# Rotated MoBA keys transposed by VectorE 32×32 squares and a DRAM round trip, in place of PE transposes through PSUM

A Trainium2 kernel in raw Bass, reviewed for correctness before it was run.

## The reference

~~~python
import jax, jax.numpy as jnp
from jax import lax
import numpy as np
D_MODEL = 1024
BATCH = 1
SEQ = 256
DEPTH = 1
D_MIX = D_MODEL
GLA_HEADS = 4
GLA_HEAD_V = (D_MIX // 2) // GLA_HEADS
GLA_HEAD_K = GLA_HEAD_V // 2
GLA_GATE_RANK = 16
GLA_GATE_TAU = 16.0
GLA_CHUNK = 64
MOBA_HEADS = 4
MOBA_HEAD_DIM = (D_MIX - GLA_HEADS * GLA_HEAD_V) // MOBA_HEADS
MOBA_BLOCK = 256
MOBA_TOPK = 3
MOBA_QUERY_GROUP = 8
ROPE_THETA = 10000.0
D_FF = -(-8 * D_MODEL // (3 * 256)) * 256
EPS = 1e-6
GLA_QK = GLA_HEADS * GLA_HEAD_K
GLA_V = GLA_HEADS * GLA_HEAD_V
MOBA_W = MOBA_HEADS * MOBA_HEAD_DIM
IN_SIZES = (GLA_QK, GLA_QK, GLA_V, GLA_V, GLA_GATE_RANK, MOBA_W, MOBA_W, MOBA_W)
IN_OFFSETS = tuple(int(o) for o in np.cumsum((0,) + IN_SIZES))
D_IN_PROJ = IN_OFFSETS[-1]
kernel_name = "hymba_gla_moba_hybrid_block"
def rms_norm(x, gain):
    xf = x.astype(jnp.float32)
    y = xf * lax.rsqrt(jnp.mean(xf * xf, axis=-1, keepdims=True) + EPS)
    return (y * gain.astype(jnp.float32)).astype(x.dtype)
def rotary(x, positions):
    half = x.shape[-1] // 2
    inv_freq = jnp.power(ROPE_THETA, -jnp.arange(half, dtype=jnp.float32) / half)
    ang = positions.astype(jnp.float32)[:, :, None] * inv_freq
    cos = jnp.cos(ang)[:, None]
    sin = jnp.sin(ang)[:, None]
    xf = x.astype(jnp.float32)
    x1, x2 = xf[..., :half], xf[..., half:]
    return jnp.concatenate([x1 * cos - x2 * sin, x2 * cos + x1 * sin], axis=-1).astype(x.dtype)
def gla_chunked(q, k, v, log_a):
    B, H, S, dk = q.shape
    dv = v.shape[-1]
    nc = S // GLA_CHUNK
    rs = lambda t: t.reshape(B, H, nc, GLA_CHUNK, t.shape[-1])
    q = rs(q) * (dk ** -0.5)
    k = rs(k)
    v = rs(v)
    b = jnp.cumsum(rs(log_a), axis=3)
    b_last = b[:, :, :, -1:, :]
    q_dec = q * jnp.exp(b)
    k_inv = k * jnp.exp(-b)
    causal = jnp.tril(jnp.ones((GLA_CHUNK, GLA_CHUNK), dtype=bool))
    a = jnp.where(causal, jnp.einsum('bhncd,bhnsd->bhncs', q_dec, k_inv), 0.0)
    o_intra = jnp.einsum('bhncs,bhnsv->bhncv', a, v)
    k_to_end = k * jnp.exp(b_last - b)
    u = jnp.einsum('bhncd,bhncv->bhndv', k_to_end, v)
    chunk_decay = jnp.exp(b_last[:, :, :, 0, :])
    def step(state, inp):
        d, u_c = inp
        return d[..., None] * state + u_c, state
    _, s_prev = lax.scan(step, jnp.zeros((B, H, dk, dv), jnp.float32),
                         (jnp.moveaxis(chunk_decay, 2, 0), jnp.moveaxis(u, 2, 0)))
    s_prev = jnp.moveaxis(s_prev, 0, 2)
    o_inter = jnp.einsum('bhncd,bhndv->bhncv', q_dec, s_prev)
    return (o_intra + o_inter).reshape(B, H, S, dv)
def moba_attention(q, k, v):
    B, H, S, dh = q.shape
    nb = -(-S // MOBA_BLOCK)
    s_pad = nb * MOBA_BLOCK
    pad = ((0, 0), (0, 0), (0, s_pad - S), (0, 0))
    q_p, k_p, v_p = jnp.pad(q, pad), jnp.pad(k, pad), jnp.pad(v, pad)
    kb = k_p.reshape(B, H, nb, MOBA_BLOCK, dh)
    vb = v_p.reshape(B, H, nb, MOBA_BLOCK, dh)
    k_mean = jnp.mean(kb.astype(jnp.float32), axis=3)
    gate = jnp.einsum('bhsd,bhnd->bhsn', q_p.astype(jnp.float32), k_mean)
    q_blk = jnp.arange(s_pad) // MOBA_BLOCK
    past = jnp.arange(nb)[None, :] < q_blk[:, None]
    gate = jnp.where(past, gate, -jnp.inf)
    top = min(MOBA_TOPK, nb)
    _, sel = lax.top_k(gate, top)
    sel_valid = sel < q_blk[None, None, :, None]
    scale = dh ** -0.5
    bi = jnp.arange(B)[:, None, None, None]
    hi = jnp.arange(H)[None, :, None, None]
    G = MOBA_QUERY_GROUP
    def group(gi):
        start = gi * G
        qg = lax.dynamic_slice_in_dim(q_p, start, G, axis=2)
        selg = lax.dynamic_slice_in_dim(sel, start, G, axis=2)
        validg = lax.dynamic_slice_in_dim(sel_valid, start, G, axis=2)
        k_sel = kb[bi, hi, selg]
        v_sel = vb[bi, hi, selg]
        s_sel = jnp.einsum('bhgd,bhgnkd->bhgnk', qg, k_sel).astype(jnp.float32) * scale
        s_sel = jnp.where(validg[..., None], s_sel, -jnp.inf).reshape(B, H, G, top * MOBA_BLOCK)
        own = start // MOBA_BLOCK
        k_own = lax.dynamic_slice_in_dim(k_p, own * MOBA_BLOCK, MOBA_BLOCK, axis=2)
        v_own = lax.dynamic_slice_in_dim(v_p, own * MOBA_BLOCK, MOBA_BLOCK, axis=2)
        s_own = jnp.einsum('bhgd,bhkd->bhgk', qg, k_own).astype(jnp.float32) * scale
        qpos = start + jnp.arange(G)
        kpos = own * MOBA_BLOCK + jnp.arange(MOBA_BLOCK)
        s_own = jnp.where(kpos[None, :] <= qpos[:, None], s_own, -jnp.inf)
        p = jax.nn.softmax(jnp.concatenate([s_sel, s_own], axis=-1), axis=-1)
        p_sel = p[..., :top * MOBA_BLOCK].reshape(B, H, G, top, MOBA_BLOCK).astype(v.dtype)
        p_own = p[..., top * MOBA_BLOCK:].astype(v.dtype)
        return (jnp.einsum('bhgnk,bhgnkd->bhgd', p_sel, v_sel)
                + jnp.einsum('bhgk,bhkd->bhgd', p_own, v_own))
    out = lax.map(group, jnp.arange(s_pad // G))
    out = jnp.transpose(out, (1, 2, 0, 3, 4)).reshape(B, H, s_pad, dh)
    return out[:, :, :S]
def setup_inputs(seed: int = 0) -> dict:
    key = jax.random.key(seed)
    ks = jax.random.split(key, 16)
    f32 = jnp.float32
    nrm = lambda k, shape, fan: jax.random.normal(k, shape, f32) * (fan ** -0.5)
    gain = lambda k, shape: 1.0 + 0.02 * jax.random.normal(k, shape, f32)
    x = jax.random.normal(ks[0], (BATCH, SEQ, D_MODEL), f32)
    offsets = jax.random.randint(ks[1], (BATCH, 1), 0, 1024, dtype=jnp.int32)
    positions = (offsets + jnp.arange(SEQ, dtype=jnp.int32)[None, :]).astype(jnp.int32)
    return {
        "x": x,
        "positions": positions,
        "norm1_gain": gain(ks[2], (DEPTH, D_MODEL)),
        "w_in": nrm(ks[3], (DEPTH, D_MODEL, D_IN_PROJ), D_MODEL),
        "w_gate_up": nrm(ks[4], (DEPTH, GLA_GATE_RANK, GLA_QK), GLA_GATE_RANK),
        "b_gate": 0.1 * jax.random.normal(ks[5], (DEPTH, GLA_QK), f32),
        "gla_out_gain": gain(ks[6], (DEPTH, GLA_HEAD_V)),
        "moba_out_gain": gain(ks[7], (DEPTH, MOBA_HEAD_DIM)),
        "w_out": nrm(ks[8], (DEPTH, D_MIX, D_MODEL), D_MIX),
        "norm2_gain": gain(ks[9], (DEPTH, D_MODEL)),
        "w_ffn_gate": nrm(ks[10], (DEPTH, D_MODEL, D_FF), D_MODEL),
        "w_ffn_up": nrm(ks[11], (DEPTH, D_MODEL, D_FF), D_MODEL),
        "w_ffn_down": nrm(ks[12], (DEPTH, D_FF, D_MODEL), D_FF),
        "final_norm_gain": gain(ks[13], (D_MODEL,)),
    }
def reference(x, positions, norm1_gain, w_in, w_gate_up, b_gate, gla_out_gain, moba_out_gain,
              w_out, norm2_gain, w_ffn_gate, w_ffn_up, w_ffn_down, final_norm_gain):
    B, S, _ = x.shape
    dt = x.dtype
    to_heads = lambda t, h: t.reshape(B, S, h, -1).transpose(0, 2, 1, 3)
    for l in range(DEPTH):
        h = rms_norm(x, norm1_gain[l])
        proj = h @ w_in[l]
        parts = [proj[..., IN_OFFSETS[i]:IN_OFFSETS[i + 1]] for i in range(len(IN_SIZES))]
        gq, gk, gv, gr, g_low, mq, mk, mv = parts
        gate_logit = (g_low @ w_gate_up[l] + b_gate[l]).astype(jnp.float32)
        log_a = jax.nn.log_sigmoid(gate_logit) / GLA_GATE_TAU
        o_gla = gla_chunked(to_heads(gq, GLA_HEADS).astype(jnp.float32),
                            to_heads(gk, GLA_HEADS).astype(jnp.float32),
                            to_heads(gv, GLA_HEADS).astype(jnp.float32),
                            to_heads(log_a, GLA_HEADS)).astype(dt)
        o_gla = rms_norm(o_gla.transpose(0, 2, 1, 3), gla_out_gain[l])
        o_gla = (o_gla * jax.nn.silu(gr.reshape(B, S, GLA_HEADS, GLA_HEAD_V))).reshape(B, S, GLA_V)
        q_m = rotary(to_heads(mq, MOBA_HEADS), positions)
        k_m = rotary(to_heads(mk, MOBA_HEADS), positions)
        o_moba = moba_attention(q_m, k_m, to_heads(mv, MOBA_HEADS))
        o_moba = rms_norm(o_moba.transpose(0, 2, 1, 3), moba_out_gain[l]).reshape(B, S, MOBA_W)
        x = x + jnp.concatenate([o_gla, o_moba], axis=-1) @ w_out[l]
        h = rms_norm(x, norm2_gain[l])
        x = x + (jax.nn.silu(h @ w_ffn_gate[l]) * (h @ w_ffn_up[l])) @ w_ffn_down[l]
    return rms_norm(x, final_norm_gain)
_drawn_inputs = setup_inputs
def setup_inputs(seed=0):
    import zlib
    import numpy as np
    out = dict(_drawn_inputs(seed))
    spreads = {}
    factors = {'b_gate': 3.565,
     'gla_out_gain': 7.518,
     'moba_out_gain': 4.533,
     'norm2_gain': 4.757,
     'final_norm_gain': 2.75}
    for name, (base, spread) in spreads.items():
        noise = np.random.default_rng([zlib.crc32(name.encode()), seed]).standard_normal(out[name].shape)
        drawn = base * np.exp(spread * noise) if base else spread * noise
        out[name] = __import__('jax').numpy.asarray(drawn.astype(out[name].dtype))
    for name, factor in factors.items():
        out[name] = (out[name] * factor).astype(out[name].dtype)
    return out
~~~

## The kernel before

This version passed the check below.

Parts that the change does not touch are left out, as marked.

~~~python
from contextlib import ExitStack
import numpy as np
import concourse.bass as bass
from concourse import mybir
P = 128
SEQ, D = 256, 1024
T = SEQ // P
KC = D // P
HEADS = 4
DV = 128
DK = 64
PAIRS = HEADS // 2
MID = P // 2
RANK = 16
TAU = 16.0
QK = HEADS * DK
W = HEADS * DV
HALF = DV // 2
D_FF = 2816
EPS = 1e-6
ROPE_THETA = 10000.0
GQK, GV, GR, LOW, MQ, MK, MV = np.cumsum([0, 2 * QK, W, W, RANK, W, W]).tolist()
BLOCKS = (GQK, MQ, MK, MV, GV, GR)
FF = 256
PHASES = D_FF // FF
UNIT = 2048
RAW, RING = 3, 6
IN_UNITS, OUT_UNITS = 2 * len(BLOCKS), 4
EARLY = 2
PHASE0 = IN_UNITS + OUT_UNITS
UNITS = PHASE0 + 3 * PHASES
LOOPED = (PHASES - 3) // 2
LOW_COPIES = [P, KC, P // (2 * RANK), RANK]
SCALE = float(DV) ** -0.5
GATE_UP_BANKS = ((0, 3), (2, 1))
SQUARE = 32
QUADS = P // SQUARE
TURNED, MOVED = (0, 1), (2, 3)
GLA_TILES = 4 * PAIRS + PAIRS
MOBA_TILES = T * HEADS
X2T_BANKS = (3, 2)
X3_PARTS = ((0, 0, 512), (0, 512, 1024), (1, 0, 512), (1, 512, 768), (1, 768, 1024))
LAST_BANKS = (2, 0)
ROOT_D = float(D) ** -0.5
OUT1_DVE = ((0, 384), (384, 704))
OUT1_ACT = (704, 1024)
MASKED = -3.0e38
PI_BELOW = float(np.nextafter(np.float32(np.pi), np.float32(0)))
MAGIC = 1.5 * 2.0 ** 23
NORM1_ROW, NORM2_ROW, GLA_ROW, MOBA_ROW, GAIN_ROWS = 0, KC, 2 * KC, 2 * KC + 1, 2 * KC + 2
TWO_PI_BITS, TWO_PI_SCALE = 0x6487ED5110B4611A62633145C, 96
# ... lines 52 to 63 left out
def build_block(nc, x, positions, norm1_gain, w_in, w_gate_up, b_gate, gla_out_gain, moba_out_gain,
                w_out, norm2_gain, w_ffn_gate, w_ffn_up, w_ffn_down, final_norm_gain, inv_freq, out):
    f32, f32r, i32 = mybir.dt.float32, mybir.dt.float32r, mybir.dt.int32
    ALU = mybir.AluOpType
    ACT = mybir.ActivationFunctionType
    AX = mybir.AxisListType
    with ExitStack() as ctx:
        def sb(name, shape, dt=f32):
            return ctx.enter_context(nc.sbuf_tensor(name, [P, *shape], dt))
        def sem(name):
            return ctx.enter_context(nc.semaphore(name))
        acc = ctx.enter_context(nc.psum_tensor("acc", [P, 4, 512], f32))
        aux = ctx.enter_context(nc.psum_tensor("aux", [P, 4, 512], f32))
# ... lines 77 to 118 left out
        reuse_c = sb("reuse_c", [1536])
        reuse_d = sb("reuse_d", [1024])
        reuse_e = sb("reuse_e", [2048])
        reuse_f = sb("reuse_f", [2048])
        gate_bias = mv[:, 0, W - QK:W]
        rot_tmp = mv[:, :, 0:HEADS * HALF].rearrange("p t (h d) -> p t h d", h=HEADS)
# ... lines 125 to 131 left out
        warm = w_lo[:, RING - 1, 0:SEQ]
        gain_rows = reuse_d[:, 0:P]
        other_rows = reuse_d[:, P:2 * P]
        gain_f = reuse_a[:, :]
        gqk = reuse_a[:, :].rearrange("p (t n) -> p t n", t=T)
# ... lines 137 to 143 left out
        q_cum, k_end = (reuse_c[:, 1024 + QK * i:1024 + QK * (i + 1)] for i in range(2))
        gla_rows = reuse_c[:, 0:GLA_TILES * P].rearrange("p (n c i) -> p c n i", c=QUADS, i=SQUARE)
        gla_squares = reuse_f[:, 0:GLA_TILES * P].rearrange("p (c n i) -> p c n i", c=QUADS, i=SQUARE)
        squares = reuse_c[:, 0:1024]
        silu_g = reuse_c[:, 0:512].rearrange("p (t n) -> p t n", t=T)
        hiddenT = reuse_c[:, 1024:1536]
        hidden = reuse_c[:, 512:1024].rearrange("p (t n) -> p t n", t=T)
        out_sb = reuse_e[:, :].rearrange("p (t n) -> p t n", t=T)
        gla_headsT = reuse_b[:, :].rearrange("p (t h s) -> p t h s", t=T, h=HEADS)
        head_squares_sb = reuse_c[:, 0:1024].rearrange("p (t c h i) -> p t c h i", t=T, c=QUADS, i=SQUARE)
        m_raw = reuse_d[:, :].rearrange("p (t h d) -> p t h d", t=T, h=HEADS)
        o_moba = m_raw
        m_flat = reuse_d[:, :].rearrange("p (t n) -> p t n", t=T)
        m_rot = reuse_e[:, :].rearrange("p (w t h d) -> p w t h d", w=2, t=T, h=HEADS)
        s_0 = reuse_e[:, 0:512].rearrange("p (h k) -> p h k", h=HEADS)
        s_1 = reuse_e[:, 512:1536].rearrange("p (h k) -> p h k", h=HEADS)
        m_columns = reuse_a[:, :].rearrange("p (c n i) -> p c n i", c=QUADS, i=SQUARE)
        mT_q = reuse_f[:, 0:1024].rearrange("p (t h s) -> p t h s", t=T, h=HEADS)
        mT_k = reuse_f[:, 1024:2048].rearrange("p (h s) -> p h s", h=HEADS)
        m_rows = reuse_e[:, 0:1024].rearrange("p (n c i) -> p c n i", c=QUADS, i=SQUARE)
        m_squares = reuse_c[:, 0:1024].rearrange("p (c n i) -> p c n i", c=QUADS, i=SQUARE)
        probT = reuse_f[:, 0:1536].rearrange("p (b h q) -> p b h q", b=3, h=HEADS)
        silu_r = reuse_f[:, 0:1024].rearrange("p (t h v) -> p t h v", t=T, h=HEADS)
        x2T_left = reuse_b[:, :].rearrange("p (t k s) -> p t k s", t=T, k=4)
        x2_squares = reuse_d[:, :].rearrange("p (t c k i) -> p t c k i", t=T, c=QUADS, i=SQUARE)
        ang, turns, turns_lo, sin_arg = (reuse_e[:, n * T * HALF:(n + 1) * T * HALF] for n in range(4))
        x_loaded = [sem(f"x_loaded_{t}") for t in range(T)]
        rows_loaded = sem("rows_loaded")
        norm1_loaded = sem("norm1_loaded")
        low_loaded = sem("low_loaded")
        bias_loaded = sem("bias_loaded")
        first_loaded = [sem(f"first_loaded_{n}") for n in range(4 * EARLY)]
        warm_built = sem("warm_built")
        row0_hi_ready = sem("row0_hi_ready")
# ... lines 178 to 214 left out
        block_ready = sem("block_ready")
        rotated = sem("rotated")
        lowT_ready = sem("lowT_ready")
        logits_in_psum = sem("logits_in_psum")
        logits_ready = sem("logits_ready")
        soft_ready = sem("soft_ready")
        log_a_ready = sem("log_a_ready")
        cum_in_psum = sem("cum_in_psum")
        cum_exp_ready = sem("cum_exp_ready")
        gla_ops_ready = sem("gla_ops_ready")
        gla_squares_ready = sem("gla_squares_ready")
        glaT_ready = sem("glaT_ready")
        m_squares_ready = sem("m_squares_ready")
        m_moved_out = sem("m_moved_out")
        m_columns_back = sem("m_columns_back")
        mT_q_ready = sem("mT_q_ready")
        mT_in_psum = sem("mT_in_psum")
        mT_by_act = sem("mT_by_act")
        mT_by_dve = sem("mT_by_dve")
        a_zeroed = sem("a_zeroed")
        a_in_psum = sem("a_in_psum")
        a_ready = sem("a_ready")
        scores_in_psum = sem("scores_in_psum")
        max_ready = sem("max_ready")
        probs_ready = sem("probs_ready")
        probT_in_psum = sem("probT_in_psum")
        probT_by_act = sem("probT_by_act")
        probT_by_dve = sem("probT_by_dve")
        moba_in_psum = sem("moba_in_psum")
        update_in_psum = sem("update_in_psum")
        states_ready = sem("states_ready")
        gla_in_psum = sem("gla_in_psum")
        sq_ready = sem("sq_ready")
        silu_r_ready = sem("silu_r_ready")
# ... lines 249 to 268 left out
        hiddenT_hi_ready = sem("hiddenT_hi_ready")
        hiddenT_lo_ready = sem("hiddenT_lo_ready")
        down_in_psum = sem("down_in_psum")
        x3_ready = sem("x3_ready")
        x3_sums_ready = sem("x3_sums_ready")
        gained = sem("gained")
        partial_in_psum = sem("partial_in_psum")
        partial_added = sem("partial_added")
        ms_first_ready = sem("ms_first_ready")
        ms_ready = sem("ms_ready")
        out0_left_ready = sem("out0_left_ready")
        out0_right_ready = sem("out0_right_ready")
        out1_by_dve = sem("out1_by_dve")
        out1_right_ready = sem("out1_right_ready")
        m_moves = nc.dram_tensor("m_moves", (P, QUADS, MOBA_TILES * SQUARE), f32).ap()
        block = ctx.enter_context(nc.Block())
        @block.sync
        def _(sp):
            def load_first(n):
                sp.dma_start(raw[:, n // 4, (n % 4) * 512:(n % 4 + 1) * 512],
                             w_in[0, n * P:(n + 1) * P, BLOCKS[0]:BLOCKS[0] + 512]).then_inc(first_loaded[n], 16)
            for t in range(T):
                sp.dma_start(x_sb[:, t, :], x[0, t * P:(t + 1) * P, :]).then_inc(x_loaded[t], 16)
            for n in range(KC):
                load_first(n)
            def load_unit(slot, parts):
                for dst, src in parts:
                    sp.dma_start(dst, src).then_inc(raw_loaded[slot], 16)
            def rows_unit(slot, w, row, n_rows, col, width):
                buf = raw[:, slot, :].rearrange("p (k n) -> p k n", k=n_rows)
                half = n_rows // 2
# ... lines 300 to 302 left out
            def gate_up_unit(slot, j, h):
                buf = raw[:, slot, :].rearrange("p (k w n) -> p k w n", k=4, w=2)
                rows = slice(4 * P * h, 4 * P * (h + 1))
                load_unit(slot, [(buf[:, :, g, :], w[0, rows, bass.ds(j * FF, FF)].rearrange("(k p) n -> p k n", p=P))
                                 for g, w in enumerate((w_ffn_gate, w_ffn_up))])
            def down_unit(slot, j):
                buf = raw[:, slot, :].rearrange("p (k n) -> p k n", k=2)
                load_unit(slot, [(buf[:, k, :], w_ffn_down[0, bass.ds(j * FF + k * P, P), :]) for k in range(2)])
            def raw_free(u):
                if isinstance(u, int) and u < RAW + EARLY:
                    sp.wait_ge(first_lo_ready, 4 * (u - RAW + 1))
                else:
                    sp.wait_ge(lo_ready, u - RAW - EARLY + 1)
            sp.dma_start(low_raw[:, :, :], w_in[0, :, LOW:LOW + RANK].rearrange("(k p) n -> p k n", p=P)).then_inc(low_loaded, 16)
            for u in range(EARLY, RAW):
                rows_unit(u, w_in[0], (u % 2) * 4 * P, 4, BLOCKS[u // 2], 512)
            for row, n_rows, src in ((NORM2_ROW, KC, norm2_gain.rearrange("l (k p) -> (l k) p", p=P)),
                                     (GLA_ROW, 1, gla_out_gain), (MOBA_ROW, 1, moba_out_gain)):
                sp.dma_start(other_rows[row - KC:row - KC + n_rows, :], src).then_inc(rows_loaded, 16)
            sp.wait_ge(up_zeroed, 1)
            for n in range(2):
                sp.dma_start(w_up[n * RANK:(n + 1) * RANK, :], w_gate_up[0]).then_inc(up_loaded, 16)
            sp.dma_start(gate_bias, b_gate.to_broadcast([P, QK])).then_inc(bias_loaded, 16)
            def in_units(lo, hi):
                for u in range(lo, hi):
                    raw_free(u)
                    rows_unit(u % RAW, w_in[0], (u % 2) * 4 * P, 4, BLOCKS[u // 2], 512)
            def squares_out(ready, n, moves, squares, moved):
                sp.wait_ge(ready, n)
                sp.dma_start(moves, squares.rearrange("p c n i -> p c (n i)")).then_inc(moved, 16)
            def columns_back(moved, moves, columns, landed):
                sp.wait_ge(moved, 16)
                for c in range(QUADS):
                    sp.dma_start(columns[SQUARE * c:SQUARE * (c + 1)].rearrange("p g n i -> p g (n i)"),
                                 moves[:, c, :].rearrange("(g j) n -> j g n", g=QUADS)).then_inc(landed, 16)
            in_units(RAW, 11)
            squares_out(m_squares_ready, 1, m_moves, m_squares, m_moved_out)
            columns_back(m_moved_out, m_moves, m_columns, m_columns_back)
            in_units(11, IN_UNITS)
            for n in range(OUT_UNITS):
                u = IN_UNITS + n
                raw_free(u)
                rows_unit(u % RAW, w_out[0], ((n + 2) % 4) * 2 * P, 2, 0, D)
            def ffn_units(j, u, slot, with_down=True):
                for h in range(2):
                    raw_free(u + h)
                    gate_up_unit((slot + h) % RAW, j, h)
                if with_down:
                    raw_free(u + 2)
                    down_unit((slot + 2) % RAW, j - 1)
            ffn_units(0, PHASE0, PHASE0, with_down=False)
            ffn_units(1, phase_unit(1), phase_unit(1))
            sp.wait_ge(x2_ready, 2 * T)
            sp.dma_start(gain_f, final_norm_gain.unsqueeze(0).to_broadcast([P, D])).then_inc(gain_f_loaded, 16)
            with sp.Fori(0, LOOPED) as i:
                for a in range(2):
                    ffn_units(i * 2 + (2 + a), i * 6 + phase_unit(2 + a), phase_unit(2 + a))
# ... lines 360 to 362 left out
            for ready, n, t, (lo, hi) in ((out0_left_ready, 1, 0, (0, 512)), (out0_right_ready, 1, 0, (512, D)),
                                          (out1_by_dve, 1, 1, OUT1_DVE[0]), (out1_by_dve, 2, 1, OUT1_DVE[1])):
                sp.wait_ge(ready, n)
                sp.dma_start(out[0, t * P:(t + 1) * P, lo:hi], out_sb[:, t, lo:hi]).then_inc(out_stored, 16)
            sp.wait_ge(out_stored, 16 * 5)
        @block.gpsimd
        def _(pool):
# ... lines 370 to 433 left out
        def _(pe):
# ... lines 435 to 463 left out
            pe.wait_ge(freq_loaded, 16)
            nc.tensor.transpose(acc[0:HALF, 0, 0:1], freq_row, ident[0:1, 0:1]).then_inc(freq_in_psum, 1)
            warm_up(2)
            pe.wait_ge(x_loaded[1], 16)
            x_transposed(1, range(4))
            pe.wait_ge(gains_ready, 1)
            pe.wait_ge(freq_ready, 1)
            nc.tensor.transpose(freq, freq_col.to_broadcast([HALF, P]), ident[0:HALF, 0:HALF]).then_inc(freq_in_psum, 1)
            pe.wait_ge(pos_cast, 1)
            nc.tensor.transpose(acc[:, 3, KC:KC + T], pos_rows, ident[0:T, 0:T]).then_inc(pos_in_psum, 1)
            def first_row(k):
                right_hi, right_lo = weights(k // 4, 512, k % 4)
# ... lines 476 to 490 left out
            def other_gains():
                pe.wait_ge(gains_ready, 1)
                pe.wait_ge(rows_loaded, 48)
                nc.tensor.transpose(aux[:, 3, 0:GAIN_ROWS - KC], other_rows[0:GAIN_ROWS - KC, :],
                                    ident[0:GAIN_ROWS - KC, 0:GAIN_ROWS - KC]).then_inc(gains_in_psum, 1)
            def gate_low():
# ... lines 497 to 500 left out
                for k in range(KC):
                    left = w_hi[:, RING - 1, k * P:(k + 1) * P]
                    nc.tensor.matmul(aux[:, 2, 0:SEQ], left, aT_hi[:, k, :], start=k == 0, stop=False)
                    last = nc.tensor.matmul(aux[:, 2, 0:SEQ], left, aT_lo[:, k, :], start=False, stop=k == KC - 1)
                last.then_inc(low_in_psum, 1)
            def in_unit(u, midway=()):
                b, h = u // 2, u % 2
                unit_ready(u)
                if b >= 2 and h == 0:
                    pe.wait_ge(block_ready, 2 * (b - 1))
                for t in range(T):
# ... lines 512 to 516 left out
                    if t == 0:
                        for step in midway:
                            step()
                last.then_inc(unit_used, 1)
            def transposes(bank, blocks):
                for n, src in enumerate(blocks):
                    last = nc.tensor.transpose(aux[:, bank, n * P:(n + 1) * P], src, ident[:, :])
                return last
            def logits():
                pe.wait_ge(lowT_ready, 1)
                pe.wait_ge(up_loaded, 32)
                for t in range(T):
                    last = nc.tensor.matmul(aux[:, 1, t * QK:(t + 1) * QK], lowT[:, t * P:(t + 1) * P], w_up[:, :], start=True, stop=True)
                last.then_inc(logits_in_psum, 1)
            def cumulate():
                pe.wait_ge(log_a_ready, 1)
                pe.wait_ge(consts_built, 1)
                nc.tensor.matmul(aux[:, 2, :], tri_mid[:, :], log_hi, start=True, stop=False)
                nc.tensor.matmul(aux[:, 2, :], tri_mid[:, :], log_lo, start=False, stop=True)
                for t, tri in enumerate((tri_rest, tri_cum)):
                    cols, dst = slice(t * QK, (t + 1) * QK), slice((1 - t) * QK, (2 - t) * QK)
                    nc.tensor.matmul(aux[:, 3, dst], tri[:, :], log_hi[:, cols], start=True, stop=False)
                    last = nc.tensor.matmul(aux[:, 3, dst], tri[:, :], log_lo[:, cols], start=False, stop=True)
                last.then_inc(cum_in_psum, 1)
            def moba_k_transposed():
                pe.wait_ge(rotated, 2)
                for n, bank in enumerate((3, 0)):
                    transposes(bank, [m_rot[:, 1, t, h, :] for h in (2 * n, 2 * n + 1)
                                      for t in range(T)]).then_inc(mT_in_psum, 1)
            def gla_scores():
                pe.wait_ge(glaT_ready, 1)
                for t in range(T):
                    for pair in range(PAIRS):
                        col = (t * PAIRS + pair) * P
                        for par in range(2):
                            rows = slice(par * DK, (par + 1) * DK)
                            n = t * PAIRS + pair
                            last = nc.tensor.matmul(aux[:, 1 + par, col:col + P], glaT[rows, 2 * PAIRS + n, :],
                                                    glaT[rows, n, :], start=True, stop=True)
                last.then_inc(a_in_psum, 1)
            def moba_scores():
                pe.wait_ge(mT_q_ready, 1)
                pe.wait_ge(mT_by_act, 1)
                pe.wait_ge(mT_by_dve, 1)
                pe.wait_ge(a_ready, 2)
                for h in range(HEADS):
                    last = nc.tensor.matmul(aux[:, 1, h * P:(h + 1) * P], mT_q[:, 0, h, :], mT_k[:, h, 0:P],
                                            start=True, stop=True)
                last.then_inc(scores_in_psum, 1)
                for h in range(HEADS):
                    last = nc.tensor.matmul(aux[:, 2 + h // 2, (h % 2) * SEQ:(h % 2 + 1) * SEQ], mT_q[:, 1, h, :],
                                            mT_k[:, h, :], start=True, stop=True)
                    if h % 2:
                        last.then_inc(scores_in_psum, 1)
            def probs_transposed():
                pe.wait_ge(probs_ready, 2)
                for bank, (s, k) in enumerate(((s_0, 0), (s_1, 0), (s_1, P))):
                    transposes(bank, [s[:, h, k:k + P] for h in range(HEADS)]).then_inc(probT_in_psum, 1)
            def moba_outputs():
                pe.wait_ge(probT_by_act, 2)
                pe.wait_ge(probT_by_dve, 1)
                pe.wait_ge(block_ready, 8)
                for t, bank in ((0, 3), (1, 0)):
                    for h in range(HEADS):
                        for k in range(t + 1):
                            last = nc.tensor.matmul(aux[:, bank, h * DV:(h + 1) * DV], probT[:, t + k, h, :],
                                                    mv[:, k, h * DV:(h + 1) * DV], start=k == 0, stop=k == t)
                    last.then_inc(moba_in_psum, 1)
            def gla_updates():
                pe.wait_ge(block_ready, 10)
                pe.wait_ge(gla_ops_ready, 4)
                for pair in range(PAIRS):
                    for par in range(2):
                        h, rows = 2 * pair + par, slice(par * DK, (par + 1) * DK)
                        cols = slice(h * DV, (h + 1) * DV)
                        last = nc.tensor.matmul(aux[rows, 1, cols], k_end[:, h * DK:(h + 1) * DK], gv[:, 0, cols],
                                                start=True, stop=True)
                last.then_inc(update_in_psum, 1)
            def gla_outputs():
                pe.wait_ge(a_ready, 2)
                pe.wait_ge(states_ready, 2)
                for t in range(T):
                    for h in range(HEADS):
                        cols = slice(h * DV, (h + 1) * DV)
                        last = nc.tensor.matmul(aux[:, 1 + t, cols], a_gla[:, t, h, :], gv[:, t, cols],
                                                start=True, stop=t == 0)
                        if t:
                            last = nc.tensor.matmul(aux[:, 1 + t, cols], glaT[:, 4 * PAIRS + h // 2, :], state[:, h, :],
                                                    start=False, stop=True)
                    last.then_inc(gla_in_psum, 1)
            def heads_transposed(group, banks):
                for t, bank in enumerate(banks):
                    n = 2 * group + t
                    pe.wait_ge(heads_ready, n + 1)
                    o = (o_moba, o_gla)[group]
                    transposes(bank, [o[:, t, h, :] for h in range(HEADS)]).then_inc(headsT_in_psum, 1)
            def out_product(t, group, n):
                for k in range(4):
# ... lines 615 to 622 left out
            def x2_right_transposed(t):
                pe.wait_ge(x2_ready, 2 * t + 2)
                transposes(X2T_BANKS[t], [x_sb[:, t, k * P:(k + 1) * P] for k in range(4, KC)]).then_inc(x2T_in_psum, 1)
            def gate_up(slot, h, t, parity, midway=None):
                for k in range(4):
                    last = product(aux[:, GATE_UP_BANKS[parity][t], :], 4 * h + k, t, *weights(slot, 512, k),
                                   h == 0 and k == 0, h == 1 and k == 3)
                    if k == 1 and midway is not None:
                        midway()
                if t == 1:
                    last.then_inc(unit_used, 1)
# ... lines 634 to 649 left out
            def down(slot, j, first=False):
                hiddenT_ready(j)
                for t in range(T):
                    for n in range(2):
                        last = down_part(slot, t, 512 * n, 512 * n + 512, first)
                last.then_inc(unit_used, 1)
            def gate_up_phase(u, slot, parity):
                for h in range(2):
                    unit_ready(u + h)
                    for t in range(T):
                        gate_up((slot + h) % RING, h, t, parity)
            def ffn_phase(j, u, slot, parity, first=False):
                gate_up_phase(u, slot, parity)
                unit_ready(u + 2)
                down((slot + 2) % RING, j, first=first)
            midway = {2: [logits], 7: [moba_k_transposed], 8: [moba_scores],
                      9: [probs_transposed], 10: [moba_outputs, gla_updates], 11: [lambda: heads_transposed(0, (3, 0)), gla_outputs]}
            after = {3: [cumulate], 7: [gla_scores]}
            for k in range(KC):
                first_row(k)
            gate_low()
            other_gains()
            for u in range(EARLY, IN_UNITS):
                in_unit(u, midway.get(u, ()))
                for step in after.get(u, ()):
                    step()
            for t in range(T):
                pe.wait_ge(headsT_hi_ready, t + 1)
                pe.wait_ge(headsT_lo_ready, t + 1)
                pe.wait_ge(block_ready, 10) if t == 0 else pe.wait_ge(silu_r_ready, 2)
                for n in range(2):
# ... lines 681 to 691 left out
            for t in range(T):
                for h in range(2):
# ... lines 694 to 696 left out
                    gate_up((PHASE0 + h) % RING, h, t, 0,
                            (lambda: x2_right_transposed(1)) if t == 0 and h == 0 else None)
            ffn_phase(1, phase_unit(1), phase_unit(1), 1, first=True)
            with pe.Fori(0, LOOPED) as i:
                for a in range(2):
# ... lines 702 to 714 left out
            for t, lo, hi in X3_PARTS[:2]:
                down_part(final, t, lo, hi, last=True).then_inc(down_in_psum, 1)
            down_part(before, 1, 512, D, stop=True).then_inc(partial_in_psum, 1)
            down_part(final, *X3_PARTS[2], last=True).then_inc(down_in_psum, 1)
            for bank, (t, lo, hi) in zip(LAST_BANKS, X3_PARTS[3:]):
                for k in range(2):
                    last = product(aux[:, bank, 0:hi - lo], k, t, *weights(final, D, k, lo, hi), k == 0, k == 1, aT_hi, aT_lo)
                last.then_inc(down_in_psum, 1)
        @block.scalar
        def _(act):
# ... lines 725 to 733 left out
            def split_as(slot, fills, used=None):
                act.wait_ge(raw_loaded[slot % RAW], fills * 32)
                if used is not None:
                    act.wait_ge(unit_used, used)
                nc.scalar.copy(w_hi[:, slot % RING, :], raw[:, slot % RAW, :]).then_inc(hi_ready, 1)
            def split(u):
                split_as(u, fill(u), u - RING + 1 if u >= RING else None)
# ... lines 741 to 757 left out
            def split_first(n):
                act.wait_ge(first_loaded[n], 16)
                cols = slice((n % 4) * 512, (n % 4 + 1) * 512)
                nc.scalar.copy(w_hi[:, n // 4, cols], raw[:, n // 4, cols]).then_inc(first_hi_ready, 1)
            act.wait_ge(gains_ready, 1)
            take_xT((0, 1))
# ... lines 764 to 767 left out
            act.wait_ge(low_loaded, 16)
            nc.scalar.copy(low_w[:, :, :, 0, :], low_raw[:, :, :].unsqueeze(2).to_broadcast(LOW_COPIES)).then_inc(low_hi_ready, 1)
            split(2)
            for t in range(T):
# ... lines 772 to 793 left out
            nc.scalar.preload_act_table(ACT.Exp)
            take_block(1, m_flat)
            split(8)
            def move_gla(pairs):
                for g, c in pairs:
                    last = nc.scalar.copy(glaT[SQUARE * c:SQUARE * (c + 1), :, SQUARE * g:SQUARE * (g + 1)],
                                          gla_squares[SQUARE * g:SQUARE * (g + 1), c, :, :])
                return last
            moves = [(g, c) for g in range(QUADS) for c in range(QUADS)]
            act.wait_ge(gla_squares_ready, 1)
            move_gla(moves[:7])
            act.wait_ge(rotated, 1)
            take_block(2, m_flat)
            move_gla(moves[7:]).then_inc(glaT_ready, 1)
            act.wait_ge(glaT_ready, 1)
            act.wait_ge(rotated, 2)
            act.wait_ge(mT_in_psum, 1)
            nc.scalar.copy(mT_k[:, 0:2, :], aux[:, 3, :].rearrange("p (h s) -> p h s", h=2)).then_inc(mT_by_act, 1)
            split(9)
            take_block(3, mv)
            act.wait_ge(m_columns_back, 16 * QUADS)
            nc.scalar.copy(mT_q.rearrange("p t h (g i) -> p (t h) g i", g=QUADS),
                           m_columns.rearrange("p g n i -> p n g i")).then_inc(mT_q_ready, 1)
            split(10)
            split(11)
            for t, s in ((0, s_0), (1, s_1)):
                act.wait_ge(max_ready, t + 1)
                for h in range(HEADS):
                    c = t * HEADS + h
                    last = nc.scalar.activation(s[:, h, :], s[:, h, :], ACT.Exp, bias=neg_max[:, c:c + 1], scale=SCALE,
                                                accum_out=row_sum[:, c:c + 1])
                last.then_inc(probs_ready, 1)
            nc.scalar.preload_act_table(ACT.Silu)
            for b in range(2):
                act.wait_ge(probT_in_psum, b + 1)
                nc.scalar.copy(probT[:, b, :, :], aux[:, b, :].rearrange("p (h q) -> p h q", h=HEADS)).then_inc(probT_by_act, 1)
            split(12)
            take_block(4, gv)
            split(13)
            split(14)
            for t, bank in ((0, 3), (1, 0)):
                act.wait_ge(moba_in_psum, t + 1)
                nc.scalar.activation(squares[:, t * W:(t + 1) * W], aux[:, bank, :], ACT.Square).then_inc(sq_ready, 1)
            split(15)
            split(16)
            def take_headsT(group, banks):
                row = (MOBA_ROW, GLA_ROW)[group]
                base = group * HEADS
                for t, bank in enumerate(banks):
                    act.wait_ge(headsT_in_psum, 2 * group + t + 1)
                    nc.scalar.mul(aT_hi[:, base:base + HEADS, t * P:(t + 1) * P],
                                  aux[:, bank, :].rearrange("p (h q) -> p h q", h=HEADS),
                                  gains[:, row:row + 1]).then_inc(headsT_hi_ready, 1)
            def take_r(t):
# ... lines 848 to 859 left out
            def move_heads(t, groups):
                act.wait_ge(heads_turned, t + 1)
                for g in groups:
                    for c in range(QUADS):
                        last = nc.scalar.copy(gla_headsT[SQUARE * c:SQUARE * (c + 1), t, :, SQUARE * g:SQUARE * (g + 1)],
                                              head_squares_sb[SQUARE * g:SQUARE * (g + 1), t, c, :, :])
                last.then_inc(heads_by_act, 1)
# ... lines 867 to 916 left out
            def take_hiddenT(dst, src):
                nc.scalar.copy(dst, src.rearrange("p (k s) -> p k s", k=2)).then_inc(hiddenT_hi_ready, 1)
            def ffn_phase(j, u, fills, slot, parity, n_units=3):
                act.wait_ge(hiddenT_built, j)
# ... lines 921 to 953 left out
        def _(dve):
# ... lines 955 to 1042 left out
            def rotate(which):
# ... lines 1044 to 1046 left out
                a, b = m_raw[:, :, :, 0:HALF], m_raw[:, :, :, HALF:DV]
                out_a, out_b = m_rot[:, which, :, :, 0:HALF], m_rot[:, which, :, :, HALF:DV]
                nc.vector.tensor_tensor(out_a, a, cos, ALU.mult)
                nc.vector.tensor_tensor(out_b, b, cos, ALU.mult)
                then(nc.vector.tensor_tensor(rot_tmp, b, sin, ALU.mult))
                then(nc.vector.tensor_tensor(out_a, out_a, rot_tmp, ALU.subtract))
                then(nc.vector.tensor_tensor(rot_tmp, a, sin, ALU.mult))
                nc.vector.tensor_tensor(out_b, out_b, rot_tmp, ALU.add).then_inc(rotated, 1)
            dve.wait_ge(cum_exp_ready, 1)
            dve.wait_ge(block_ready, 2)
            nc.vector.scalar_tensor_tensor(out=q_mid, in0=gqk[:, :, 0:QK], scalar=float(DK) ** -0.5, in1=q_mid,
                                           op0=ALU.mult, op1=ALU.mult).then_inc(gla_ops_ready, 1)
            nc.vector.tensor_tensor(k_mid, gqk[:, :, QK:2 * QK], k_mid, ALU.mult).then_inc(gla_ops_ready, 1)
            nc.vector.scalar_tensor_tensor(out=q_cum, in0=gqk[:, 1, 0:QK], scalar=float(DK) ** -0.5, in1=q_cum,
                                           op0=ALU.mult, op1=ALU.mult).then_inc(gla_ops_ready, 1)
            nc.vector.tensor_tensor(k_end, gqk[:, 0, QK:2 * QK], k_end, ALU.mult).then_inc(gla_ops_ready, 1)
            dve.wait_ge(gla_ops_ready, 3)
            nc.vector.transpose(gla_squares, gla_rows).then_inc(gla_squares_ready, 1)
            split(6)
            split(7)
            rotate(0)
            dve.wait_ge(rotated, 1)
            nc.vector.transpose(m_squares, m_rows).then_inc(m_squares_ready, 1)
            rotate(1)
            split(8)
            dve.wait_ge(mT_in_psum, 2)
            nc.vector.tensor_copy(mT_k[:, 2:4, :], aux[:, 0, :].rearrange("p (h s) -> p h s", h=2)).then_inc(mT_by_dve, 1)
            split(9)
            dve.wait_ge(a_zeroed, 1)
            dve.wait_ge(consts_built, 1)
            mask = gla_mask[:, :].bitcast(i32).unsqueeze(1).to_broadcast([P, PAIRS, P])
            for t, bank in ((0, 1), (1, 2)):
                dve.wait_ge(a_in_psum, 1)
                for par in range(2):
                    last = nc.vector.copy_predicated(a_gla[:, t, par:HEADS:2, :], mask,
                                                     aux[:, 1 + par, t * PAIRS * P:(t + 1) * PAIRS * P]
                                                     .rearrange("p (a s) -> p a s", a=PAIRS))
                last.then_inc(a_ready, 1)
            dve.wait_ge(scores_in_psum, 1)
            then(nc.vector.tensor_tensor(s_0, aux[:, 1, :].rearrange("p (h k) -> p h k", h=HEADS),
                                         causal[:, P:2 * P].unsqueeze(1).to_broadcast([P, HEADS, P]), ALU.add))
            then(nc.vector.reduce_max(row_max[:, 0:HEADS], s_0, AX.X))
# ... lines 1089 to 1104 left out
            def head_squares(group):
                dve.wait_ge(sq_ready, 2 * group + 2)
                then(nc.vector.reduce_sum(ss_h[:, group, :], squares.rearrange("p (c v) -> p c v", v=DV), AX.X))
            def normed(group, t, bank, dst):
                factor = rstd_h[:, group, t * HEADS:(t + 1) * HEADS].unsqueeze(2).to_broadcast([P, HEADS, DV])
                return nc.vector.tensor_tensor(dst, aux[:, bank, :].rearrange("p (h v) -> p h v", h=HEADS), factor, ALU.mult)
            dve.wait_ge(probs_ready, 2)
            then(nc.vector.scalar_tensor_tensor(out=l2_h[:, :], in0=row_sum[:, :], scalar=EPS, in1=row_sum[:, :],
# ... lines 1113 to 1122 left out
            dve.wait_ge(rstd_h_ready, 1)
            for t, bank in ((0, 3), (1, 0)):
                normed(0, t, bank, o_moba[:, t, :, :]).then_inc(heads_ready, 1)
            split(15)
            split(16)
# ... lines 1128 to 1276 left out
_INS = ["x", "positions", "norm1_gain", "w_in", "w_gate_up", "b_gate", "gla_out_gain", "moba_out_gain", "w_out",
        "norm2_gain", "w_ffn_gate", "w_ffn_up", "w_ffn_down", "final_norm_gain"]
def kernel(**inputs):
# ... lines 1280 to 1286 left out
    args = [nc.dram_tensor(f"in_{name}", a.shape, _mybir.dt.from_np(a.dtype), kind="ExternalInput").ap()
            for name, a in arrays.items()]
    out = nc.dram_tensor("out", (1, SEQ, D), _mybir.dt.float32, kind="ExternalOutput").ap()
# ... lines 1290 to 1293 left out
~~~

## The change

The change takes the key transposes off TensorE and removes two PSUM evacuations, one on ScalarE and one on VectorE. The rotated keys now follow the route the queries already take: VectorE transposes 32×32 squares, one DMA writes them to a DRAM scratch tensor, and four DMAs bring them back with each quadrant on its partitions. The columns land in `reuse_f`, and the score matmuls read them in place through a strided `mT_k` view, with no regrouping copy. The semaphores of the old path are replaced by `k_squares_ready`, `k_moved_out` and `k_columns_back`.

~~~diff
--- before.py
+++ after.py
@@ -158,9 +158,12 @@
         s_0 = reuse_e[:, 0:512].rearrange("p (h k) -> p h k", h=HEADS)
         s_1 = reuse_e[:, 512:1536].rearrange("p (h k) -> p h k", h=HEADS)
         m_columns = reuse_a[:, :].rearrange("p (c n i) -> p c n i", c=QUADS, i=SQUARE)
         mT_q = reuse_f[:, 0:1024].rearrange("p (t h s) -> p t h s", t=T, h=HEADS)
-        mT_k = reuse_f[:, 1024:2048].rearrange("p (h s) -> p h s", h=HEADS)
+        mT_k = reuse_f[:, 1024:2048].rearrange("p (g t h i) -> p t h g i", g=QUADS, t=T, h=HEADS)
+        k_columns = reuse_f[:, 1024:2048].rearrange("p (g n i) -> p g n i", g=QUADS, i=SQUARE)
+        k_rows = reuse_e[:, 1024:2048].rearrange("p (n c i) -> p c n i", c=QUADS, i=SQUARE)
+        k_squares = reuse_d[:, :].rearrange("p (c n i) -> p c n i", c=QUADS, i=SQUARE)
         m_rows = reuse_e[:, 0:1024].rearrange("p (n c i) -> p c n i", c=QUADS, i=SQUARE)
         m_squares = reuse_c[:, 0:1024].rearrange("p (c n i) -> p c n i", c=QUADS, i=SQUARE)
         probT = reuse_f[:, 0:1536].rearrange("p (b h q) -> p b h q", b=3, h=HEADS)
         silu_r = reuse_f[:, 0:1024].rearrange("p (t h v) -> p t h v", t=T, h=HEADS)
@@ -227,11 +230,11 @@
         m_squares_ready = sem("m_squares_ready")
         m_moved_out = sem("m_moved_out")
         m_columns_back = sem("m_columns_back")
         mT_q_ready = sem("mT_q_ready")
-        mT_in_psum = sem("mT_in_psum")
-        mT_by_act = sem("mT_by_act")
-        mT_by_dve = sem("mT_by_dve")
+        k_squares_ready = sem("k_squares_ready")
+        k_moved_out = sem("k_moved_out")
+        k_columns_back = sem("k_columns_back")
         a_zeroed = sem("a_zeroed")
         a_in_psum = sem("a_in_psum")
         a_ready = sem("a_ready")
         scores_in_psum = sem("scores_in_psum")
@@ -280,8 +283,9 @@
         out0_right_ready = sem("out0_right_ready")
         out1_by_dve = sem("out1_by_dve")
         out1_right_ready = sem("out1_right_ready")
         m_moves = nc.dram_tensor("m_moves", (P, QUADS, MOBA_TILES * SQUARE), f32).ap()
+        k_moves = nc.dram_tensor("k_moves", (P, QUADS, MOBA_TILES * SQUARE), f32).ap()
         block = ctx.enter_context(nc.Block())
         @block.sync
         def _(sp):
             def load_first(n):
@@ -337,9 +341,12 @@
                                  moves[:, c, :].rearrange("(g j) n -> j g n", g=QUADS)).then_inc(landed, 16)
             in_units(RAW, 11)
             squares_out(m_squares_ready, 1, m_moves, m_squares, m_moved_out)
             columns_back(m_moved_out, m_moves, m_columns, m_columns_back)
+            squares_out(k_squares_ready, 1, k_moves, k_squares, k_moved_out)
             in_units(11, IN_UNITS)
+            sp.wait_ge(glaT_ready, 1)
+            columns_back(k_moved_out, k_moves, k_columns, k_columns_back)
             for n in range(OUT_UNITS):
                 u = IN_UNITS + n
                 raw_free(u)
                 rows_unit(u % RAW, w_out[0], ((n + 2) % 4) * 2 * P, 2, 0, D)
@@ -537,13 +544,8 @@
                     cols, dst = slice(t * QK, (t + 1) * QK), slice((1 - t) * QK, (2 - t) * QK)
                     nc.tensor.matmul(aux[:, 3, dst], tri[:, :], log_hi[:, cols], start=True, stop=False)
                     last = nc.tensor.matmul(aux[:, 3, dst], tri[:, :], log_lo[:, cols], start=False, stop=True)
                 last.then_inc(cum_in_psum, 1)
-            def moba_k_transposed():
-                pe.wait_ge(rotated, 2)
-                for n, bank in enumerate((3, 0)):
-                    transposes(bank, [m_rot[:, 1, t, h, :] for h in (2 * n, 2 * n + 1)
-                                      for t in range(T)]).then_inc(mT_in_psum, 1)
             def gla_scores():
                 pe.wait_ge(glaT_ready, 1)
                 for t in range(T):
                     for pair in range(PAIRS):
@@ -555,18 +557,17 @@
                                                     glaT[rows, n, :], start=True, stop=True)
                 last.then_inc(a_in_psum, 1)
             def moba_scores():
                 pe.wait_ge(mT_q_ready, 1)
-                pe.wait_ge(mT_by_act, 1)
-                pe.wait_ge(mT_by_dve, 1)
+                pe.wait_ge(k_columns_back, 16 * QUADS)
                 pe.wait_ge(a_ready, 2)
                 for h in range(HEADS):
-                    last = nc.tensor.matmul(aux[:, 1, h * P:(h + 1) * P], mT_q[:, 0, h, :], mT_k[:, h, 0:P],
+                    last = nc.tensor.matmul(aux[:, 1, h * P:(h + 1) * P], mT_q[:, 0, h, :], mT_k[:, 0, h],
                                             start=True, stop=True)
                 last.then_inc(scores_in_psum, 1)
                 for h in range(HEADS):
                     last = nc.tensor.matmul(aux[:, 2 + h // 2, (h % 2) * SEQ:(h % 2 + 1) * SEQ], mT_q[:, 1, h, :],
-                                            mT_k[:, h, :], start=True, stop=True)
+                                            mT_k[:, :, h], start=True, stop=True)
                     if h % 2:
                         last.then_inc(scores_in_psum, 1)
             def probs_transposed():
                 pe.wait_ge(probs_ready, 2)
@@ -661,9 +662,9 @@
             def ffn_phase(j, u, slot, parity, first=False):
                 gate_up_phase(u, slot, parity)
                 unit_ready(u + 2)
                 down((slot + 2) % RING, j, first=first)
-            midway = {2: [logits], 7: [moba_k_transposed], 8: [moba_scores],
+            midway = {2: [logits], 8: [moba_scores],
                       9: [probs_transposed], 10: [moba_outputs, gla_updates], 11: [lambda: heads_transposed(0, (3, 0)), gla_outputs]}
             after = {3: [cumulate], 7: [gla_scores]}
             for k in range(KC):
                 first_row(k)
@@ -805,11 +806,8 @@
             act.wait_ge(rotated, 1)
             take_block(2, m_flat)
             move_gla(moves[7:]).then_inc(glaT_ready, 1)
             act.wait_ge(glaT_ready, 1)
-            act.wait_ge(rotated, 2)
-            act.wait_ge(mT_in_psum, 1)
-            nc.scalar.copy(mT_k[:, 0:2, :], aux[:, 3, :].rearrange("p (h s) -> p h s", h=2)).then_inc(mT_by_act, 1)
             split(9)
             take_block(3, mv)
             act.wait_ge(m_columns_back, 16 * QUADS)
             nc.scalar.copy(mT_q.rearrange("p t h (g i) -> p (t h) g i", g=QUADS),
@@ -1067,11 +1065,11 @@
             rotate(0)
             dve.wait_ge(rotated, 1)
             nc.vector.transpose(m_squares, m_rows).then_inc(m_squares_ready, 1)
             rotate(1)
+            dve.wait_ge(rotated, 2)
+            nc.vector.transpose(k_squares, k_rows).then_inc(k_squares_ready, 1)
             split(8)
-            dve.wait_ge(mT_in_psum, 2)
-            nc.vector.tensor_copy(mT_k[:, 2:4, :], aux[:, 0, :].rearrange("p (h s) -> p h s", h=2)).then_inc(mT_by_dve, 1)
             split(9)
             dve.wait_ge(a_zeroed, 1)
             dve.wait_ge(consts_built, 1)
             mask = gla_mask[:, :].bitcast(i32).unsqueeze(1).to_broadcast([P, PAIRS, P])
~~~

## The check

The check is the build for the chip, then a run in the instruction-level simulator with its race detector on. The run must end, and the outputs must be finite and agree with the reference within bounds. The ways it can end:

A. it passes
B. a data race: two accesses to the same memory (SBUF, PSUM or DRAM) that nothing orders, a PSUM bank conflict among them
C. a semaphore race: a wait that different increments can meet, or an increment or clear that is not ordered with a wait and can change what the wait sees
D. deadlock or hang: instructions wait on each other for ever, whether the build finds the cycle, the simulator stops, or the run times out
E. NaN or inf turns up in an output or on the way
F. wrong values: finite, but they differ from the reference by more than the check allows
G. a read of memory that was never written or still holds another tile's data, or an access out of bounds
H. the build refuses the kernel: no space, an operand or instruction that the hardware rules do not allow, or a check of the builder such as low-precision accumulation
I. the chip stops the program with an error

## The review, before the run

**Least trusted: `mv`, shared by ScalarE and VectorE.** `rot_tmp = mv[:, :, 0:HEADS * HALF]` places the rotation scratch in columns 0–255 of both token tiles of `mv`. `rotate(1)` writes it twice and reads it twice on VectorE. ScalarE's `take_block(3, mv)` writes the value projection over the same bytes.

The old code ordered the two. ScalarE ran `act.wait_ge(rotated, 2)` and `act.wait_ge(mT_in_psum, 1)` before `split(9)` and `take_block(3, mv)`. TensorE also waited for `rotated` 2 in the middle of unit 7. All of these waits are removed.

What still precedes `take_block(3, mv)`:
- ScalarE waits for `rotated` 1, takes block 2, finishes `move_gla` and waits for its own `glaT_ready`. `rotate(1)` can only start once block 2 is taken, so it runs beside these steps.
- `split(9)` needs unit 9 in raw slot 0. SP's `raw_free(9)` asks for `lo_ready` ≥ 9−3−2+1 = 5, which is unit 6. VectorE splits unit 6 before `rotate(0)`. The other wait is `unit_used` ≥ 4.
- Block 3 in PSUM needs units 6 and 7, both split before `rotate(0)`, and `block_ready` ≥ 4. Unit 7 has no midway step any more.

None of these implies `rotated` 2. The wait for `m_columns_back` comes after `take_block(3, mv)` and covers only the queries. The body of `take_block` is not shown. Its callers place the `rotated` waits outside it, as for block 2, so a hidden wait is unlikely.

By time the two are close. After block 2, ScalarE has nine small copies and a 2048-wide copy, while VectorE has six 512-element `tensor_tensor` operations and possibly the query transpose. A happens-before detector needs no actual overlap. If they did overlap, either the keys or the values would be corrupted.

**Checked and found safe**
- `k_squares` over `m_raw` in `reuse_d`: the reads in `rotate(1)` precede it on VectorE, and `rotated` 2 is awaited. The later `o_moba` writes follow through `k_moved_out`, `k_columns_back`, scores and probabilities.
- `k_columns` over `gla_squares` (`reuse_f` 1024–1279): SP waits for `glaT_ready` before `columns_back`.
- `probT` over `mT_k`: `probT_in_psum` follows the score matmuls on TensorE.
- `k_rows` is exactly `m_rot[:, 1]`. `s_1` overwrites part of it later, behind VectorE's wait on `scores_in_psum`, which follows the key transpose through `k_squares_ready` and `k_columns_back`.
- Layout: the square transpose and the return DMAs give `k_columns[d, g, (t h), i]` = token 128t+32g+i. `mT_k` reads this as t, h, g, i, so 4×32 = 128 and 2×4×32 = 256 columns come out in key order.
- Counts: one DMA out gives 16, and four back give 64 = `16 * QUADS`. The DRAM read waits for the write.
- PSUM: bank 0 loses a user. Bank 3 is free by the time of the scores, since `mT_q_ready` follows ScalarE's earlier work. Banks 1 and 2 still wait for `a_ready` 2.
- Deadlock: SP blocks on `k_squares_ready` before loading unit 11, but blocks 2 and 3 need only units up to 7, and `a_ready` only up to 9. `raw_free(11)` needs unit 8's low split, which follows the key transpose. No cycle results.
- Build: the multi-dimensional moving operand has at most three free dims and 256 columns. A shape check against the flat output is a small risk.
- Numerics: the path only moves fp32 values, with no extra rounding.

The missing order on `mv` stays open. Restoring `act.wait_ge(rotated, 2)` before `take_block(3, mv)` would close it.

Chances: A 9%, B 80%, C 1%, D 2%, E 1%, F 3%, G 1%, H 3%, I 0%.

Forecast: B

## The result

The version failed with a data race.

~~~text
RaceCondition: Single-core race (core 0)
WRITE(mv) without proper synchronization with prior op WRITE(mv) which is DVE instruction #75, but this WRITE is only synchronized with DVE instructions through #69.
Prior Instruction I-1935 : DVE TensorTensor wait:S[dve_seq]>=28 out=[dt.float32@mv_set:[[1024, 128], [512, 2], [1, 256]]] in=[dt.float32@reuse_d_set:[[1024, 128], [128, 8], [1, 64]], dt.float32@sin_t_set:[[128, 128], [64, 2], [0, 4], [1, 64]]] op=AluOpType.mult  update:S[dve_seq]++1
Current Instruction I-1506 : ACT Activation wait:S[rstd_ready]>=1 out=[dt.float32@mv_set:[[1024, 128], [1, 512]]] in=[dt.float32@acc_set+1024:[[2048, 128], [1, 512]], 0, dt.float32@rstd_set:[[6, 128], [1, 1]], 0] func=ActivationFunctionType.Copy  update:S[block_ready]++1
~~~

## The repair

A later version passed the same check. Against the failing version:

~~~diff
--- before.py
+++ after.py
@@ -801,18 +801,19 @@
                                           gla_squares[SQUARE * g:SQUARE * (g + 1), c, :, :])
                 return last
             moves = [(g, c) for g in range(QUADS) for c in range(QUADS)]
             act.wait_ge(gla_squares_ready, 1)
             move_gla(moves[:7])
             act.wait_ge(rotated, 1)
             take_block(2, m_flat)
             move_gla(moves[7:]).then_inc(glaT_ready, 1)
             act.wait_ge(glaT_ready, 1)
+            act.wait_ge(rotated, 2)
             split(9)
             take_block(3, mv)
             act.wait_ge(m_columns_back, 16 * QUADS)
             nc.scalar.copy(mT_q.rearrange("p t h (g i) -> p (t h) g i", g=QUADS),
                            m_columns.rearrange("p g n i -> p n g i")).then_inc(mT_q_ready, 1)
             split(10)
             split(11)
             for t, s in ((0, s_0), (1, s_1)):
                 act.wait_ge(max_ready, t + 1)
~~~

## Why

**The fault.** `rot_tmp = mv[:, :, 0:HEADS * HALF]` borrows columns 0–255 of both token tiles of `mv` as VectorE scratch for `rotate`. ScalarE's `take_block(3, mv)` later fills the same tensor with the value projection.

Before the change, ScalarE ran `act.wait_ge(rotated, 2)` and `act.wait_ge(mT_in_psum, 1)` ahead of `split(9)` and `take_block(3, mv)`. Either wait put block 3 after `rotate(1)`: the second did so through `pe.wait_ge(rotated, 2)` in `moba_k_transposed`. The change deleted both waits along with the PSUM copy they stood beside, and removed TensorE's step from unit 7. The deleted waits had also been protecting `mv`, a buffer that no changed line names; it appears in the diff only in the context line `take_block(3, mv)`.

**The message.** The current instruction is an ACT `Copy` that writes 512 columns of `mv` from offset 0, reads `acc_set+1024` and increments `block_ready`. That is the first token tile of `take_block(3, mv)`.

The prior instruction is a VectorE multiply into `[512, 2], [1, 256]` of `mv`. It reads `reuse_d` from offset 0 and `sin_t`. That is `then(nc.vector.tensor_tensor(rot_tmp, a, sin, ALU.mult))`, the fifth operation of `rotate`.

The numbers fit if the count covers only the VectorE instructions printed in this stretch. If #69 is the last operation of `rotate(0)`, which increments `rotated` to 1, then #70 is the transpose into `m_squares`. The first five operations of `rotate(1)` are then #71 to #75. ScalarE's last relevant wait is `act.wait_ge(rotated, 1)`, so it is ordered with VectorE only "through #69".

The later waits do not reach further. `glaT_ready` is ScalarE's own increment. Unit 9 and block 3 depend on splits that VectorE makes before `rotate(0)`. The wait shown on the racing instruction is `rstd_ready`, not `rotated`. The wait for `m_columns_back` comes after the write and follows only the query transpose.

**The repair.** The one added line is `act.wait_ge(rotated, 2)` after the wait on `glaT_ready`. The second increment of `rotated` sits on the final add of `rotate(1)`. That add reads `rot_tmp`, and the multiply before it is wrapped in `then(...)`, which the log shows incrementing `dve_seq`; that the add waits for that count is inferred, since the body of `then` is left out. So when `rotated` reaches 2, both scratch writes have landed and the last read of the scratch is done.

This cures the fault: it orders the actual last user of the scratch before the new owner of the bytes. It also covers the hazard of that final read against ScalarE's write, which the message shown does not mention. The wait adds no cycle: the old version had the same wait at the same place, VectorE's printed program up to the end of `rotate(1)` is unchanged, and ScalarE has already taken block 2, which `rotate(1)` rotates. The repaired version passed.

The repair touches nothing in the new key path. The `k_squares`, `k_moves`, `k_columns` and strided `mT_k` lines, and their three semaphores, are the same in the passing version and had no part in the failure.

**Not settled.** The checker reports missing order, so the log does not say whether the two instructions overlapped in time in this run. The body of `take_block` and the opening lines of `rotate` are left out. A wait placed just before `take_block(3, mv)`, after `split(9)`, should serve equally well; not run.

## On a chip

It could do harm: ScalarE and VectorE would both write columns 0–255 of `mv` with no semaphore between them, so late scratch could overwrite values, or early values could replace the scratch and spoil the rotated keys. The Trainium skill's "Trainium Architecture — The Big Picture" says that engines run independently and that unsynchronised access to the same memory is a real hazard. Whether the timing would make the two meet on a chip is not shown.

## The review in hindsight

The review named the right buffer, the right pair of writers and the deleted waits, and forecast the right letter. The deciding step was to ask what else `act.wait_ge(rotated, 2)` had been ordering once its visible purpose, the PSUM copy, was gone. It answered with `rot_tmp = mv[:, :, 0:HEADS * HALF]` against `take_block(3, mv)`.

It then tried each remaining wait as a substitute: `rotated` 1, `glaT_ready`, the raw slot for unit 9, the blocks behind unit 7, and `m_columns_back`. It showed that "None of these implies `rotated` 2". The checker's "only synchronized with DVE instructions through #69" says the same thing.

Its judgement that a hidden `rotated` wait inside `take_block` was unlikely agrees with the log, where the racing instruction waits on `rstd_ready` and is ordered with VectorE only through #69. The one-line fix it proposed, the restored wait before `take_block(3, mv)`, is what the repair does; the repair puts it ahead of `split(9)`. The parts it listed as safe went unchanged into the passing version.

## What to carry to other kernels

When a change deletes a wait together with the operation beside it, list everything later on that engine, and on engines that wait for it, that the wait also ordered, not only the deleted operation. Look first for scratch views that alias a buffer with a different later owner, since the diff may never mention that buffer. For each such pair, find a remaining wait that covers the scratch's last read as well as its last write. A wait on an earlier count of the same semaphore, here `rotated` 1 instead of 2, does not do it.
